# A change to a kernel

A Trainium2 kernel in Tile for eight cores. Each change is traced through the code before it is run; then its result is given, and at the end why.

## The inputs

From the reference program:

~~~python
D_MODEL = 1024
BATCH = 1
SEQ = 512
DEPTH = 1
GRID_W = 64
CTX_LEN = 256
N_MIXERS = 2
EPS = 1e-6
GLA_HEADS = 4
GLA_KDIM = D_MODEL // 2
GLA_VDIM = D_MODEL
GLA_KHEAD = GLA_KDIM // GLA_HEADS
GLA_VHEAD = GLA_VDIM // GLA_HEADS
GLA_GATE_RANK = 16
GLA_GATE_NORM = 16.0
GLA_CHUNK = 64
POOL_WINDOWS = (2, 4, 8, 16)
POOL_GROUP = D_MODEL // len(POOL_WINDOWS)
N_EXPERTS = 16
N_EXPERT_GROUPS = 4
EXPERTS_PER_GROUP = N_EXPERTS // N_EXPERT_GROUPS
TOP_K = 2
D_EXPERT = D_MODEL // 2
kernel_name = 'hybrid_gla_pool_moe_prefix_dit'
_drawn_inputs = setup_float32
def setup_float32(seed: int = 0) -> dict:
    key = jax.random.key(0)
    ks = jax.random.split(key, 24)
    n_gla = len(range(0, DEPTH, N_MIXERS))
    n_pool = len(range(1, DEPTH, N_MIXERS))
    f32 = jnp.float32
    def nrm(k, shape, fan):
        return jax.random.normal(k, shape, f32) * (fan ** -0.5)
    def rnd(k, shape, s):
        return jax.random.normal(k, shape, f32) * s
    return {
        'x': rnd(ks[0], (BATCH, SEQ, D_MODEL), 1.0),
        'c': rnd(ks[1], (BATCH, D_MODEL), 1.0),
        'ctx': rnd(ks[2], (BATCH, CTX_LEN, D_MODEL), 1.0),
        'c_ctx': rnd(ks[3], (D_MODEL,), 1.0),
        'norm1_g': 1.0 + rnd(ks[4], (DEPTH, D_MODEL), 0.02),
        'norm2_g': 1.0 + rnd(ks[5], (DEPTH, D_MODEL), 0.02),
        'w_mod': 0.5 * nrm(ks[6], (DEPTH, D_MODEL, 6 * D_MODEL), D_MODEL),
        'b_mod': rnd(ks[7], (DEPTH, 6 * D_MODEL), 0.02),
        'gla_w_in': nrm(ks[8], (n_gla, D_MODEL, 2 * GLA_KDIM + 2 * GLA_VDIM), D_MODEL),
        'gla_w_gate_a': nrm(ks[9], (n_gla, 2, D_MODEL, GLA_GATE_RANK), D_MODEL),
        'gla_w_gate_b': nrm(ks[10], (n_gla, 2, GLA_GATE_RANK, GLA_KDIM), GLA_GATE_RANK),
        'gla_b_gate': rnd(ks[11], (n_gla, 2, GLA_KDIM), 0.1),
        'gla_norm_g': 1.0 + rnd(ks[12], (n_gla, GLA_VHEAD), 0.02),
        'gla_w_out': nrm(ks[13], (n_gla, GLA_VDIM, D_MODEL), GLA_VDIM),
        'pool_w': nrm(ks[14], (n_pool, len(POOL_WINDOWS), POOL_GROUP, POOL_GROUP), POOL_GROUP),
        'pool_b': rnd(ks[15], (n_pool, len(POOL_WINDOWS), POOL_GROUP), 0.02),
        'pool_scale': 1.0 + rnd(ks[16], (n_pool, D_MODEL), 0.1),
        'w_router': nrm(ks[17], (D_MODEL, N_EXPERTS), D_MODEL),
        'b_router': rnd(ks[18], (N_EXPERTS,), 0.01),
        'w_gate_e': nrm(ks[19], (DEPTH, N_EXPERTS, D_MODEL, D_EXPERT), D_MODEL),
        'w_up_e': nrm(ks[20], (DEPTH, N_EXPERTS, D_MODEL, D_EXPERT), D_MODEL),
        'w_down_e': nrm(ks[21], (DEPTH, N_EXPERTS, D_EXPERT, D_MODEL), D_EXPERT),
        'final_g': 1.0 + rnd(ks[22], (D_MODEL,), 0.02),
    }
def setup_float32(seed=0):
    import zlib
    import numpy as np
    out = dict(_drawn_inputs(seed))
    spreads = {}
    factors = {'c_ctx': 2.894,
     'norm1_g': 3.648,
     'gla_b_gate': 3.54,
     'gla_norm_g': 18.005,
     'final_g': 7.833,
     'norm2_g': 8.0,
     'b_router': 6.634}
    for name, (base, spread) in spreads.items():
        noise = np.random.default_rng([zlib.crc32(name.encode()), seed]).standard_normal(out[name].shape)
        drawn = base * np.exp(spread * noise) if base else spread * noise
        out[name] = jnp.asarray(drawn.astype(out[name].dtype))
    for name, factor in factors.items():
        out[name] = (out[name] * factor).astype(out[name].dtype)
    return out
def setup_inputs():
    return {k: jnp.asarray(v).astype(jnp.bfloat16) for k, v in setup_float32(0).items()}
~~~

## The kernel

This version passes the check below. Parts that the changes do not touch are left out, as marked.

~~~python
import contextlib
import ml_dtypes
import numpy as np
import concourse.bass as bass
from concourse import mybir
F32 = mybir.dt.float32
BF = mybir.dt.bfloat16
U8 = mybir.dt.uint8
I32 = mybir.dt.int32
AF = mybir.ActivationFunctionType
OP = mybir.AluOpType
AX = mybir.AxisListType
# ... lines 13 to 18 left out
def kernel(tc, ins, outs):
    nc = tc.nc
    V, A, P, T, S = nc.vector, nc.scalar, nc.gpsimd, nc.tensor, nc.sync
    out = outs[0]
    with contextlib.ExitStack() as stack:
        sb = stack.enter_context(tc.sbuf_pool(name="sb", bufs=1))
# ... lines 25 to 27 left out
        early = early_cm.__enter__()
        cur = [sb]
        def st(shape, dt, name, tag=None):
            return cur[0].tile(shape, dt, name=name, tag=tag or name)
        def et(shape, dt, name, tag=None):
            return early.tile(shape, dt, name=name, tag=tag or name)
        def bank(dt=F32):
            return ps.tile([128, 512] if dt == F32 else [128, 1024], dt, name="bank", tag="bank")
        def block(*outs_):
            cc = blocks.enter_context(
# ... lines 38 to 40 left out
            def send(dst, src, kw):
                r = sems.pop(0)
                n = cc.remote_dma_broadcast_einops(dst, src, remote_sem=r, **kw)
                return lambda: cc.wait_inc(r, n, acquire=[dst])
            return send
        def exchange(*moves):
            send = block(*[m[0] for m in moves])
            for w in [send(*m) for m in moves]:
                w()
            blocks.close()
        blocks = contextlib.ExitStack()
        AG = dict(repeat="R p f -> S p R f")
        A2A = dict(rearrange="R p S f -> S p R f")
        vc = st([128, 2], BF, "vc")
        S.dma_start(out=vc[:, 0:1], in_=ins["c"][0, :].rearrange("(p o) -> p o", o=1))
        A.dma_start(out=vc[:, 1:2], in_=ins["c_ctx"][:].rearrange("(p o) -> p o", o=1))
        wm = et([128, 6144], BF, "wm")
        S.dma_start(out=wm[:, 0:2048], in_=ins["w_mod"][0, :, 0:2048])
        edram = nc.inline_tensor(np.eye(128, dtype=np.float32), name="keye")
        idf_t = st([128, 128], F32, "idf")
        A.dma_start(out=idf_t[:], in_=edram[:, :])
        idf = idf_t[:]
        vb = st([64, 128], BF, "vb")
        A.preload_act_table_set("natural_log_exp_and_others")
        A.dma_start(out=vb[0:48, :], in_=ins["b_mod"][0, :].rearrange("(k p) -> k p", p=128))
        A.dma_start(out=vb[48:56, :], in_=ins["norm1_g"][0, :].rearrange("(k p) -> k p", p=128))
        A.dma_start(out=vb[56:64, :], in_=ins["norm2_g"][0, :].rearrange("(k p) -> k p", p=128))
        xt = et([128, 6, 1024], BF, "xt")
        S.dma_start(out=xt[:, 2:4, :], in_=ins["x"][0, 0:256, :].rearrange("(t p) d -> p t d", p=128))
        S.dma_start(out=xt[:, 4:6, :], in_=ins["x"][0, 256:512, :].rearrange("(t p) d -> p t d", p=128))
        wcat = et([128, 8, 416], BF, "wcat")
        win = ins["gla_w_in"][0]
        for z in range(2):
            S.dma_start(
                out=wcat[:, :, 16 * z : 16 * z + 16],
                in_=ins["gla_w_gate_a"][0, z].rearrange("(k p) c -> p k c", p=128),
            )
        pid = S.partition_id()
        hd = pid // 2
        half = pid % 2
        onesf_t = st([128, 128], F32, "onesf")
        P.memset(onesf_t[:], 1.0)
        onesf = onesf_t[:]
        idb = st([128, 128], BF, "idb")
        epsb = st([128, 1], F32, "epsb")
        P.memset(epsb[:], EPS)
        oneb = st([128, 1], F32, "oneb")
        P.memset(oneb[:], 1.0)
        wz = st([128, 512], BF, "wz")
        P.memset(wz[:], 0.0)
        def warm(n):
            p = bank()
            for _ in range(n):
                T.matmul(p[:], lhsT=wz[:, 0:128], rhs=wz[:], start=True, stop=True)
        def rsq(o, i, n, scale):
            tmp = st(list(i.shape), F32, n)
            A.activation(tmp[:], i, AF.Ln, bias=epsb[0 : i.shape[0], :], scale=scale)
            A.activation(o, tmp[:], AF.Exp, scale=-0.5)
# ... lines 99 to 101 left out
        A.activation(cs[:], cm[:], AF.Exp, scale=-1.0)
        V.tensor_scalar(cs[:], cs[:], 1.0, None, op0=OP.add)
# ... lines 104 to 107 left out
        V.tensor_tensor(sc[:, :, 1], cs[:], sc[:, :, 0], OP.subtract)
        V.tensor_copy(idb[:], idf)
        warm(7)
        pm = bank()
# ... lines 112 to 120 left out
        V.tensor_reduce(mine1[:], pm[:, 0:64].rearrange("p (f h) -> p f h", h=2), axis=AX.X, op=OP.add)
        every1 = st([128, 9, 32], F32, "every1")
        exchange((every1[:, 0:8, :], mine1[:], AG))
        xT = et([128, 8, 768], BF, "xT")
        ssq = st([128, 6], F32, "ssq")
        junk = st([128, 1024], BF, "junk")
        rst = st([128, 6], F32, "rst")
        def xtrans(t):
            pt = bank(dt=BF)
            for k in range(8):
                T.transpose(pt[:, 128 * k : 128 * k + 128], xt[:, t, 128 * k : 128 * k + 128], idb[:])
            return pt
        def xevac(t, pt, e=None):
            o, i = xT[:, :, 128 * t : 128 * t + 128], pt[:].rearrange("p (k c) -> p k c", k=8)
            if e is A:
                A.copy(o, i)
            else:
                V.tensor_copy(o, i)
        def xsq(t):
            A.activation(junk[:], xt[:, t, :], AF.Square, accum_out=ssq[:, t : t + 1])
        warm(2)
# ... lines 142 to 146 left out
        pv = bank(dt=BF)
        T.transpose(pv[:, 0:64], vb[:], idb[0:64, 0:64])
# ... lines 149 to 151 left out
        V.tensor_copy(
            every1[:, 8, :].rearrange("p (b v) -> p b v", v=2), vbt[:, 0:16].unsqueeze(2).to_broadcast([128, 16, 2])
# ... lines 154 to 158 left out
        warm(3)
        gatew = st([1, 1], F32, "gatew")
        S.dma_start(out=gatew[:], in_=mine1[0:1, 0:1])
        S.dma_start(out=wcat[:, :, 32:160], in_=win[:, bass.ds(hd * 128 + 512, 128)].rearrange("(k p) c -> p k c", p=128))
        S.dma_start(out=xt[:, 0:2, :], in_=ins["ctx"][0].rearrange("(t p) d -> p t d", p=128))
        S.dma_start(out=wcat[:, :, 288:416], in_=win[:, bass.ds(hd * 128, 128)].rearrange("(k p) c -> p k c", p=128))
        S.dma_start(out=wcat[:, :, 160:288], in_=win[:, bass.ds(pid * 128 + 1024, 128)].rearrange("(k p) c -> p k c", p=128))
        wgb = st([64, 128], BF, "wgb")
        for z in range(2):
            for h in range(2):
                S.dma_start(
                    out=wgb[32 * z + 16 * h : 32 * z + 16 * h + 16, :],
                    in_=ins["gla_w_gate_b"][0, z, :, bass.ds(hd * 128, 128)],
                )
        vb2 = st([4, 128], BF, "vb2")
        S.dma_start(out=vb2[0:2, :], in_=ins["gla_b_gate"][0, :, bass.ds(hd * 128, 128)])
        S.dma_start(out=vb2[2:4, :], in_=ins["gla_norm_g"][0].rearrange("(k p) -> k p", p=128))
# ... lines 176 to 180 left out
        S.dma_start(out=selb[:], in_=sbd[:, :])
# ... lines 182 to 184 left out
        S.dma_start(out=msk[:], in_=mdram[:, :].rearrange("p (a b) -> p a b", a=2))
        wr = st([128, 8, 1024], BF, "wr")
        S.dma_start(out=wr[:], in_=win[:, 2048:3072].rearrange("(k p) c -> p k c", p=128))
        S.dma_start(out=wm[:, 2048:6144], in_=ins["w_mod"][0, :, 2048:6144])
        wo = st([128, 8, 1024], BF, "wo")
        S.dma_start(out=wo[:], in_=ins["gla_w_out"][0].rearrange("(k p) c -> p k c", p=128))
        wrt = st([128, 8, 16], BF, "wrt")
        S.dma_start(out=wrt[:], in_=ins["w_router"].rearrange("(k p) c -> p k c", p=128))
        brt = st([64, 16], BF, "brt")
        S.dma_start(out=brt[:], in_=ins["b_router"][:].partition_broadcast(64))
# ... lines 195 to 198 left out
        for p in range(8):
            dc[p, :, 384 + p // 2 : 400 : 4] = 1
        ddram = nc.inline_tensor(dc.astype(ml_dtypes.bfloat16), name="kdispatch")
        dcb = st([64, 400], BF, "dcb")
        S.dma_start(out=dcb[:], in_=ddram[bass.ds(pid, 1)].rearrange("o a b -> (o a) b"))
        tdram = nc.inline_tensor(np.tile((-4.8e-7 * np.arange(16)).astype(np.float32), (64, 1)), name="ktie")
        tie = st([64, 16], F32, "tie")
# ... lines 206 to 213 stand in the diff
            for w, nm in ((w1, "w_gate_e"), (w3, "w_up_e")):
                S.dma_start(
                    out=w[:, g],
                    in_=ins[nm][0, bass.ds(hd + 4 * g, 1), :, bass.ds(half * 256, 256)].rearrange(
                        "o (k p) c -> p (o k) c", p=128
                    ),
                )
        w2 = st([128, 4, 2, 1024], BF, "w2")
        for g in range(4):
            S.dma_start(
                out=w2[:, g],
                in_=ins["w_down_e"][0, bass.ds(hd + 4 * g, 1), bass.ds(half * 256, 256), :].rearrange(
# ... lines 226 to 228 left out
        rsq(rst[:, 2:6], ssq[:, 2:6], "rq0", 1.0 / 1024)
        red1 = st([128, 2, 8, 2], F32, "red1")
        V.tensor_reduce(
            red1[:].rearrange("p j k v -> p (j k v)"), every1[:].rearrange("p r f -> p f r"), axis=AX.X, op=OP.add
        )
        ma = st([128, 8, 2], F32, "ma")
        V.scalar_tensor_tensor(
            ma[:], red1[:, 1], 1.0, vbt[:, 48:56].unsqueeze(2).to_broadcast([128, 8, 2]), op0=OP.add, op1=OP.mult
        )
        sh = red1[:, 0]
# ... lines 239 to 248 stand in the diff
        gz = et([128, 8, 2, 2, 16], BF, "gz")
# ... lines 250 to 255 stand in the diff
            for k in range(8):
                T.matmul(
                    p[0:64, 0:n],
                    lhsT=gw[s][:, k].rearrange("p z h r -> p (z h r)"),
                    rhs=xT[:, k, t0 : t0 + n],
                    start=(k == 0),
                    stop=(k == 7),
                )
            plo[s] = p
        def rbm(s, t0, n):
            if s not in prb:
# ... lines 267 to 279 stand in the diff
            for k in ks:
                A.activation(wh[s][:, k, a:b], wcat[:, k, 32 + a : 32 + b], AF.Copy, scale=ma[:, k, s : s + 1])
        def modlo(s, a, b, k0=0, k1=8):
            for k in range(k0, k1):
                V.scalar_tensor_tensor(
                    wl[s][:, k, a:b],
                    wcat[:, k, 32 + a : 32 + b],
                    ma[:, k, s : s + 1],
                    wh[s][:, k, a:b],
                    op0=OP.mult,
                    op1=OP.subtract,
                )
        def proj_T(cols, s, t0, n, p=None, ks=range(8)):
            p = p or bank()
            for k in ks:
                for i, w in enumerate((wh[s], wl[s])):
                    T.matmul(
                        p[:, 0:n],
                        lhsT=w[:, k, cols : cols + 128],
                        rhs=xT[:, k, t0 : t0 + n],
                        start=(k == 0 and i == 0),
                        stop=(k == 7 and i == 1),
                    )
            return p
# ... lines 304 to 309 stand in the diff
        pb = bank()
        for k in range(8):
            T.matmul(
                pb[0:64, 8:12],
                lhsT=gz[:, k].rearrange("p z h r -> p (z h r)"),
                rhs=shb[:, k].rearrange("p a b -> p (a b)"),
                start=(k == 0),
# ... lines 317 to 322 left out
        V.tensor_tensor(blo[:], bl2[:, :, 0], bl2[:, :, 1], OP.add)
# ... lines 324 to 326 left out
        rsq(rst[:, 0:2], ssq[:, 0:2], "rq1", 1.0 / 1024)
        P.tensor_tensor(wh[1][:], wcat[:, :, 32:288], ma[:, :, 1:2].to_broadcast([128, 8, 256]), OP.mult)
        prb[1], plo[1], pk_lat = bank(), bank(), bank()
# ... lines 330 to 335 left out
        def low2(s, t0, n):
            a, b = t0, t0 + n
            A.activation(lT[:, 0, a:b], low[:, a:b], AF.Identity, bias=blo[:, s : s + 1])
        def low3(s, t0, n):
            a, b = t0, t0 + n
            V.scalar_tensor_tensor(
                lT[:, 1, a:b], low[:, a:b], blo[:, s : s + 1], lT[:, 0, a:b], op0=OP.add, op1=OP.subtract
            )
        low1(*LAT)
        low2(*LAT)
# ... lines 346 to 351 stand in the diff
        modlo(0, 128, 384, 0, 4)
        A.copy(rbc[:, 0:256], prb[1][:, 0:256])
        modhi(0, 128, 384, range(4, 8))
        low1(*CTX)
        modlo(0, 128, 384, 4, 8)
        low2(*CTX)
        low3(*CTX)
        proj_T(0, *LAT, p=pk_lat, ks=range(4, 8))
        pv2 = bank(dt=BF)
        T.transpose(pv2[:, 0:4], vb2[:], idb[0:4, 0:4])
        vbt2 = st([128, 4], F32, "vbt2")
        V.tensor_copy(vbt2[:], pv2[:, 0:4])
        nbg = st([128, 2], F32, "nbg")
        V.tensor_scalar(nbg[:], vbt2[:, 0:2], -1.0, None, op0=OP.mult)
        pzs = []
        for a, b, os_ in ((256, 768, (256, 0)), (0, 256, (0, 512))):
            for d in range(2):
                n = b - a
                pz = bank()
# ... lines 371 to 379 left out
        pb2 = bank()
        for i, a in enumerate((32, 288)):
            for k in range(8):
                T.matmul(
                    pb2[:, 4 * i : 4 * i + 4],
                    lhsT=wcat[:, k, a : a + 128],
# ... lines 386 to 389 left out
        for k in range(8):
            T.matmul(
                pb2[0:4, 128:256],
                lhsT=shb[:, k].rearrange("p a b -> p (a b)"),
                rhs=wcat[:, k, 160:288],
# ... lines 395 to 400 left out
        def logsig(d):
            for d_, o, n, pz in pzs:
                if d_ == d:
                    A.activation(sp[d][:, o : o + n], pz[:, 0:n], AF.Abs, bias=vbt2[:, d : d + 1])
                    A.activation(mz[d][:, o : o + n], pz[:, 0:n], AF.Relu, bias=nbg[:, d : d + 1], scale=-1.0)
            A.activation(sp[d], sp[d], AF.Exp, scale=-1.0)
            A.activation(sp[d], sp[d], AF.Ln, bias=oneb[:])
# ... lines 408 to 416 left out
        V.tensor_tensor(bkq[:], bt[:, :, :, 0], bt[:, :, :, 1], OP.add)
# ... lines 418 to 420 left out
        P.tensor_tensor(wtmp[:], wcat[:, :, 160:288], ma[:, :, 1:2].to_broadcast([128, 8, 128]), OP.mult)
        P.tensor_tensor(wl[1][:, :, 128:256], wtmp[:], wh[1][:, :, 128:256], OP.subtract)
        ppid = P.partition_id()
        own = bass.ds(ppid * 64 + 256, 64)
        xoT = st([128, 8, 64], F32, "xoT")
        P.tensor_copy(xoT[:], xT[:, :, own])
        rob = st([128, 64], F32, "rob")
        P.tensor_copy(rob[:], rbc[:, own])
        ho = st([128, 8, 64], F32, "ho")
        hh = st([128, 8, 64], BF, "hoh")
        hl = st([128, 8, 64], BF, "hol")
        P.tensor_tensor(ho[:], xoT[:], rob[:].unsqueeze(1).to_broadcast([128, 8, 64]), OP.mult)
        P.tensor_tensor(ho[:], ho[:], ma[:, :, 0:1].to_broadcast([128, 8, 64]), OP.mult)
        P.tensor_tensor(ho[:], ho[:], sh[:, :, 0:1].to_broadcast([128, 8, 64]), OP.add)
        P.tensor_copy(hh[:], ho[:])
        P.tensor_tensor(hl[:], ho[:], hh[:], OP.subtract)
        cus, refs, dds, Es = {}, {}, {}, {}
        def gate_scan(d):
            cu = et([128, 769], F32, f"cu{d}")
            P.memset(cu[:, 0:1], 0.0)
            V.tensor_tensor_scan(cu[:, 1:769], mz[d], sp[d], 0.0, op0=OP.add, op1=OP.add)
# ... lines 442 to 446 left out
        def gate_rel(d, eng):
            eng.tensor_tensor(
                mz[d].rearrange("p (c t) -> p c t", t=128),
                cus[d],
                refs[d][:].unsqueeze(2).to_broadcast([128, 6, 128]),
                OP.subtract,
            )
            dd = st([128, 5], F32, f"dd{d}")
            eng.tensor_tensor(dd[:], refs[d][:, 1:6], refs[d][:, 0:5], OP.subtract)
# ... lines 456 to 458 left out
        def gate_exp(d):
# ... lines 460 to 463 left out
            A.activation(l, m, AF.Exp, scale=-sg)
            A.activation(E[:], m[:, la:lb], AF.Exp, scale=sg)
            A.activation(dds[d][:], dds[d][:], AF.Exp, scale=-1.0 / 16)
            Es[d] = E
        def gate_lat(d):
            E, l = Es[d], sp[d]
            ll = 256 if d == 0 else 0
            V.scalar_tensor_tensor(
                l[:, ll : ll + 512], kr[:, 256:768], bkq[:, 0, 0:1], l[:, ll : ll + 512], op0=OP.add, op1=OP.mult
            )
            V.scalar_tensor_tensor(E[:], qr[:], bkq[:, 1, 0:1], E[:], op0=OP.add, op1=OP.mult)
        def gate_ctx(d):
            cl = 0 if d == 0 else 512
            V.scalar_tensor_tensor(
                sp[d][:, cl : cl + 256], kr[:, 0:256], bkq[:, 0, 1:2], sp[d][:, cl : cl + 256], op0=OP.add, op1=OP.mult
# ... lines 479 to 481 left out
        def vmm(p, i, t):
            s = 1 if t < 2 else 0
            for k in range(8):
                for j, w in enumerate((wh[s], wl[s])):
# ... lines 486 to 491 left out
                    )
        def vevac(p, i, t):
            V.scalar_tensor_tensor(
                va[:, t, :],
                p[:, 128 * i : 128 * i + 128],
                rst[:, t : t + 1],
                bvb[:, 1 if t < 2 else 0, :],
# ... lines 499 to 517 stand in the diff
            T.matmul(pbb[:, 128 * s : 128 * s + 128], lhsT=selb[:, 128 * s : 128 * s + 128], rhs=bvr[:], start=True, stop=True)
        logsig(1)
        pvl = bank()
        for i in range(4):
            vmm(pvl, i, 2 + i)
        gate_scan(0)
# ... lines 524 to 540 left out
        pvc = bank()
# ... lines 542 to 549 left out
        for d in range(2):
            sco[d] = et([128, 4, 128], F32, f"so{d}")
            P.memset(sco[d][:], 0.0)
        def scores(d):
            l0 = 256 if d == 0 else 0
            psc = bank()
            for c in range(4):
                T.matmul(
                    psc[:, 128 * c : 128 * c + 128],
                    lhsT=sp[d][:, l0 + 128 * c : l0 + 128 * c + 128],
                    rhs=Es[d][:, 128 * c : 128 * c + 128],
                    start=True,
                    stop=True,
                )
            V.copy_predicated(
                sco[d][:], msk[:, d, :].unsqueeze(1).to_broadcast([128, 4, 128]), psc[:].rearrange("p (c t) -> p c t", c=4)
            )
        def ktrans(d):
            ch = [0, 1, 2, 3, 4] if d == 0 else [5, 4, 3, 2, 1]
            kt = kts[d]
            pk0 = bank()
            p4 = p5[:, 128 * d : 128 * d + 128]
            for i, c in enumerate(ch):
                dst = pk0[:, 128 * i : 128 * i + 128] if i < 4 else p4
                T.transpose(dst, sp[d][:, 128 * c : 128 * c + 128], idf)
            A.copy(kt[:, 0:4, :], pk0[:].rearrange("p (c t) -> p c t", c=4))
            A.copy(kt[:, 4, :], p4)
        def states(d):
            va_idx = [0, 1, 2, 3, 4] if d == 0 else [1, 0, 5, 4, 3]
            pkv = bank()
# ... lines 580 to 584 left out
            U = et([128, 5, 128], F32, f"U{d}", f"cu{d}")
            dd = dds[d]
            dcol = [0, 1, 2, 3, 4] if d == 0 else [4, 3, 2, 1, 0]
            V.tensor_copy(U[:, 0, :], kvp[0])
            for i in range(1, 5):
                V.scalar_tensor_tensor(
# ... lines 591 to 609 stand in the diff
        for d in range(2):
            for c in range(4):
                T.matmul(
                    po[:, 128 * c : 128 * c + 128], lhsT=va[:, 2 + c, 0:128], rhs=sco[d][:, c, :], start=(d == 0 and c == 0), stop=False
                )
        for d in range(2):
# ... lines 616 to 618 left out
                    po[:, 128 * c : 128 * c + 128],
                    lhsT=Ss[d][:, i, :],
                    rhs=Es[d][:, 128 * c : 128 * c + 128],
                    start=False,
                    stop=(d == 1 and i == 3),
                )
# ... lines 625 to 634 stand in the diff
        send(oall[:], osb[:], dict(rearrange="R e (S t) -> S e R t"))()
        V.tensor_copy(every2[:, 8, :], vbt[:, 16:48])
        pm2 = bank()
        for b in range(16, 48):
            T.matmul(
                pm2[:, 2 * b - 32 : 2 * b - 30],
                lhsT=wm[:, 128 * b : 128 * b + 128],
                rhs=sc[:, 0, :],
                start=True,
                stop=True,
            )
        mine2 = st([128, 32], F32, "mine2")
# ... lines 647 to 700 stand in the diff
                T.matmul(
                    plc[0:64, 0:16],
                    lhsT=s2b[:, k, i : i + 1].to_broadcast([128, 64]),
                    rhs=wrt[:, k, :],
# ... lines 705 to 718 stand in the diff
        V.tensor_copy(cE[:], plc[0:64, 0:16])
# ... lines 720 to 734 stand in the diff
        se = st([64, 16], F32, "se")
        V.tensor_tensor(se[:], sg_[:], brp[:], OP.add)
        s4 = se[:].rearrange("p (g e) -> p g e", g=4)
        pr6 = st([64, 4, 6], F32, "pr6")
        V.tensor_tensor(pr6[:, :, 0:2], s4[:, :, 0:2], s4[:, :, 2:4], OP.add)
        V.tensor_tensor(pr6[:, :, 2:5], s4[:, :, 0:3], s4[:, :, 1:4], OP.add)
        V.tensor_tensor(pr6[:, :, 5:6], s4[:, :, 0:1], s4[:, :, 3:4], OP.add)
        gsc = st([64, 4], F32, "gsc")
        V.tensor_reduce(gsc[:], pr6[:], axis=AX.X, op=OP.max)
        gb = st([64, 1], F32, "gb")
        V.tensor_reduce(gb[:], gsc[:], axis=AX.X, op=OP.max)
        V.tensor_scalar(gl_[:, 0:4], gsc[:], gb[:], None, op0=OP.is_ge)
        m1 = st([64, 4], F32, "m1")
        V.tensor_reduce(m1[:], s4, axis=AX.X, op=OP.max)
        e1 = st([64, 4, 4], F32, "e1")
        b4 = lambda ap: ap.unsqueeze(2).to_broadcast([64, 4, 4])
        V.tensor_tensor(e1[:], s4, b4(m1[:]), OP.is_equal)
        V.scalar_tensor_tensor(e1[:], e1[:], -100.0, s4, op0=OP.mult, op1=OP.add)
        m2 = st([64, 4], F32, "m2")
        V.tensor_reduce(m2[:], e1[:], axis=AX.X, op=OP.max)
# ... lines 755 to 758 left out
        V.scalar_tensor_tensor(
            ga[:], sg_[:], 1.0, e1[:].rearrange("p g e -> p (g e)"), op0=OP.mult, op1=OP.mult, accum_out=gs[:]
        )
        V.reciprocal(gs[:], gs[:])
        V.tensor_scalar(gl_[:, 8:24], ga[:], gs[:], None, op0=OP.mult)
        hx = st([64, 8, 128], BF, "hx")
# ... lines 765 to 777 stand in the diff
        T.matmul(pq[0:64, 0:32].rearrange("p (r g) -> p r g", g=4), lhsT=dcb[:, 0:64], rhs=G, start=True, stop=True)
        T.matmul(pq[0:64, 32:64].rearrange("p (r g) -> p r g", g=4), lhsT=dcb[:, 64:128], rhs=G, start=True, stop=True)
        tot = st([64, 2, 4, 4], F32, "tot")
        V.tensor_copy(tot[:], pq[0:64, 32:64].rearrange("p (h r g) -> p h g r", h=2, g=4))
        zs = st([64, 16], F32, "zs")
        P.memset(zs[:], 0.0)
        inc = st([64, 2, 17], F32, "inc")
        P.memset(inc[:], 0.0)
        for h in range(2):
            V.tensor_tensor_scan(
                inc[:, h, 1:17], tot[:, h].rearrange("p g r -> p (g r)"), zs[:], 0.0, op0=OP.add, op1=OP.add
            )
        sl = st([64, 2, 4, 4], F32, "sl")
        V.tensor_tensor(
# ... lines 792 to 794 left out
            OP.add,
        )
        cnt = st([1, 2, 4], I32, "cnt")
        V.tensor_scalar(cnt[:, :, 0:2], inc[0:1, :, 4:9:4], 1.0, None, op0=OP.add)
        V.tensor_tensor(sl[:], sl[:], G.rearrange("p (h r) g -> p h r g", h=2), OP.mult)
        V.tensor_scalar(cnt[:, :, 2:4], inc[0:1, :, 8:13:4], -1.0, 257.0, op0=OP.mult, op1=OP.add)
        slot = st([64, 8], F32, "slot")
        V.tensor_reduce(slot[:], sl[:].rearrange("p h r g -> p (h r) g"), axis=AX.X, op=OP.add)
# ... lines 803 to 805 left out
        P.memset(hsm[:], 0.0)
        P.memset(gbc[:], 0.0)
        hs = [st([128, 8, 258], BF, f"hs{h}") for h in range(2)]
        for h in range(2):
            ph = bank()
            for r in range(4):
                R = 4 * h + r
# ... lines 813 to 819 stand in the diff
        ghd = st([64, 8], F32, "ghd")
        V.tensor_reduce(ghd[:], gsel[:], axis=AX.X, op=OP.add)
        gbt = st([64, 8, 128], BF, "gbt")
        V.tensor_copy(gbt[:], ghd[:].unsqueeze(2).to_broadcast([64, 8, 128]))
        regs = [[T.shape_register(4 * h + g) for g in range(4)] for h in range(2)]
        _, vals = nc.values_load_multi_w_load_instructions(
# ... lines 826 to 833 left out
        for h in range(2):
            pg = bank()
            for r in range(4):
                T.matmul(pg[:, 0:256], lhsT=gbt[:, 4 * h + r, :], rhs=Pt[:, 4 * h + r, :], start=(r == 0), stop=(r == 3))
            A.copy(gbc[:, h, 1:257], pg[:, 0:256])
# ... lines 839 to 843 left out
        def up(h, f):
            pa, pb_ = bank(), bank()
# ... lines 846 to 860 left out
        def down(h, bs):
            for b in bs:
                p = bank()
# ... lines 864 to 869 left out
                            start=(f == 0),
                            stop=(f == 1),
                        )
                g2 = red2[:, 3, b : b + 1]
                if b % 2:
                    V.tensor_scalar(obs[:, h, b, :], p[:, 1:257], g2, None, op0=OP.mult)
# ... lines 876 to 888 stand in the diff
                for r in range(8):
                    T.matmul(
                        pf[:, 0:128],
                        lhsT=rb[:, h, r, 128 * c : 128 * c + 128],
                        rhs=idb[:],
                        start=(r == 0),
                        stop=(r == 7),
                    )
                if c:
# ... lines 898 to 981 stand in the diff
~~~

## The check

Each version is built for the chip and then run in the instruction-level simulator with its race detector on. The run must end, and the outputs must be finite and agree with the reference within bounds. A version can fail by a data race, a semaphore race, a deadlock, NaN or inf, wrong values, a read of memory that it has not written, or a refusal by the build. The simulator fills memory that was never written with NaN and refuses most reads of bytes that still belong to an earlier tile. Tile gives a tile its slot at its first write; tiles of one tag take their slots in the order in which the code first writes them, while other ready work may be reordered; a deadlock over slots is found when the kernel is built. The race detector takes semaphore waits and drains, with what follows from them, as order. Queue order serves between TensorE's matmuls and transposes, except in the row-tile case below; on another engine it does not order a compute instruction's write after an earlier compute instruction's read, whatever the distance. It also counts as data races, when nothing orders them, two engines on one PSUM bank and 32-partition quadrant, reads included; two matmuls from different row tiles of one tiling mode into one bank and quadrant; and two Pool instructions in which different Q7 cores both read or both write the same 16 partitions, the cores being counted from each operand's start partition. A wait on an engine's compute instruction covers its earlier compute instructions. Most reads of SBUF or PSUM bytes last written under another tensor's name are refused, padding included.

## Change 1, to the kernel above

~~~diff
--- before.py
+++ after.py
@@ -206,8 +206,8 @@
         S.dma_start(out=tie[:], in_=tdram[:, :])
         brp = st([64, 16], F32, "brp")
         P.tensor_tensor(brp[:], brt[:], tie[:], OP.add)
-        fgr = st([64, 128], BF, "fgr")
-        S.dma_start(out=fgr[:], in_=ins["final_g"][bass.ds(pid * 128, 128)].partition_broadcast(64))
+        fgr = st([128, 128], BF, "fgr")
+        S.dma_start(out=fgr[:], in_=ins["final_g"][bass.ds(pid * 128, 128)].partition_broadcast(128))
         w1 = st([128, 4, 8, 256], BF, "w1")
         w3 = st([128, 4, 8, 256], BF, "w3")
         for g in range(4):
@@ -239,10 +239,14 @@
         gw = [et([128, 8, 2, 2, 16], BF, f"gw{s}") for s in range(2)]
         for s in range(2):
             gt_ = et([128, 8, 32], F32, f"gt{s}")
-            V.tensor_tensor(gt_[:], wcat[:, :, 0:32], ma[:, :, s : s + 1].to_broadcast([128, 8, 32]), OP.mult)
             g4 = gt_[:].rearrange("p k (z r) -> p k z r", z=2)
-            V.tensor_copy(gw[s][:, :, :, 0, :], g4)
-            V.tensor_tensor(gw[s][:, :, :, 1, :], g4, gw[s][:, :, :, 0, :], OP.subtract)
+            hv = (slice(0, 4), slice(4, 8)) if s == 0 else (slice(0, 8),)
+            for v in hv:
+                V.tensor_tensor(gt_[:, v], wcat[:, v, 0:32], ma[:, v, s : s + 1].to_broadcast([128, v.stop - v.start, 32]), OP.mult)
+            for v in hv:
+                V.tensor_copy(gw[s][:, v, :, 0, :], g4[:, v])
+            for v in hv:
+                V.tensor_tensor(gw[s][:, v, :, 1, :], g4[:, v], gw[s][:, v, :, 0, :], OP.subtract)
         shb = st([128, 8, 2, 2], BF, "shb")
         V.tensor_copy(shb[:, :, :, 0], sh)
         V.tensor_tensor(shb[:, :, :, 1], sh, shb[:, :, :, 0], OP.subtract)
@@ -250,6 +254,10 @@
         P.memset(gz[:], 0.0)
         P.tensor_copy(gz[:, :, :, 0, :], wcat[:, :, 0:32].rearrange("p k (z r) -> p k z r", z=2))
         rbc = et([128, 768], F32, "rbc")
+        rhl = st([128, 2, 6], BF, "rhl")
+        def rsplit(a, b):
+            V.tensor_copy(rhl[:, 0, a:b], rst[:, a:b])
+            V.tensor_tensor(rhl[:, 1, a:b], rst[:, a:b], rhl[:, 0, a:b], OP.subtract)
         plo, prb = {}, {}
         def zlow(s, t0, n):
             p = plo.get(s) or bank()
@@ -267,13 +275,14 @@
                 prb[s] = bank()
             for i in range(n // 128):
                 t = t0 // 128 + i
-                T.matmul(
-                    prb[s][:, 128 * i : 128 * i + 128],
-                    lhsT=rst[:, t : t + 1].to_broadcast([128, 128]),
-                    rhs=idf,
-                    start=True,
-                    stop=True,
-                )
+                for j in range(2):
+                    T.matmul(
+                        prb[s][:, 128 * i : 128 * i + 128],
+                        lhsT=rhl[:, j, t : t + 1].to_broadcast([128, 128]),
+                        rhs=idb[:],
+                        start=(j == 0),
+                        stop=(j == 1),
+                    )
         wh = [et([128, 8, 384], BF, "whl"), et([128, 8, 256], BF, "whc")]
         wl = [et([128, 8, 384], BF, "wll"), et([128, 8, 256], BF, "wlc")]
         def modhi(s, a, b, ks=range(8)):
@@ -304,6 +313,7 @@
         LAT, CTX = (0, 256, 512), (1, 0, 256)
         zlow(*LAT)
         modhi(0, 0, 128)
+        rsplit(2, 6)
         modlo(0, 0, 128)
         rbm(*LAT)
         A.copy(rbc[:, 256:768], prb[0][:])
@@ -346,6 +356,7 @@
         xevac(0, ptc[0])
         xevac(1, ptc[1])
         low3(*LAT)
+        rsplit(0, 2)
         rbm(*CTX)
         zlow(*CTX)
         modhi(0, 128, 384, range(0, 4))
@@ -499,19 +510,23 @@
                 op0=OP.mult,
                 op1=OP.add,
             )
-        def mm_dmajor(w, hi, lo):
-            pp_ = [bank(), bank()]
-            order = [(hi, b, k) for kh in (0, 4) for b in range(8) for k in range(kh, kh + 4)]
-            order += [(lo, b, k) for b in range(8) for k in range(8)]
-            for h, b, k in order:
-                T.matmul(
-                    pp_[b // 4][:, 64 * (b % 4) : 64 * (b % 4) + 64],
+        def mmd(banks, w, order):
+            first, last = {}, {}
+            for j, (h, b, k) in enumerate(order):
+                first.setdefault(b // 4, j)
+                last[b // 4] = j
+            return [
+                lambda j=j, h=h, b=b, k=k: T.matmul(
+                    banks[b // 4][:, 64 * (b % 4) : 64 * (b % 4) + 64],
                     lhsT=w[:, k, 128 * b : 128 * b + 128],
                     rhs=h[:, k, :],
-                    start=(h is hi and k == 0 and b % 4 == 0),
-                    stop=(h is lo and k == 7 and b % 4 == 3),
-                )
-            return [p[:, 0:256].rearrange("p (k t) -> p k t", k=4) for p in pp_]
+                    start=(first[b // 4] == j),
+                    stop=(last[b // 4] == j),
+                )
+                for j, (h, b, k) in enumerate(order)
+            ]
+        def blk(p):
+            return p[:, 0:256].rearrange("p (k t) -> p k t", k=4)
         modlo(1, 0, 128)
         pbb = bank()
         for s in range(2):
@@ -591,19 +606,11 @@
                     U[:, i, :], U[:, i - 1, :], dd[:, dcol[i - 1] : dcol[i - 1] + 1], kvp[i], op0=OP.mult, op1=OP.add
                 )
                 A.activation(Ss[d][:, i - 1, :], U[:, i, :], AF.Copy, scale=dd[:, dcol[i] : dcol[i] + 1])
-        prr = mm_dmajor(wr, hh, hl)
         p5 = bank()
         scores(0)
-        rr = st([128, 8, 64], F32, "rr")
-        for i in range(2):
-            V.tensor_scalar(rr[:, 4 * i : 4 * i + 4], prr[i], -40.0, None, op0=OP.max)
+        scores(1)
         ktrans(0)
         ktrans(1)
-        scores(1)
-        sr = st([128, 8, 64], F32, "sr")
-        A.activation(sr[:], rr[:], AF.Exp, scale=-1.0)
-        A.activation(sr[:], sr[:], AF.Ln, bias=oneb[:])
-        A.activation(sr[:], sr[:], AF.Exp, scale=-1.0)
         states(0)
         states(1)
         po = bank()
@@ -625,10 +632,6 @@
         osb = et([128, 512], F32, "osb", "qr")
         osc = float(128 ** -0.5)
         A.activation(osb[:], po[:], AF.Copy, scale=osc)
-        V.tensor_tensor(sr[:], sr[:], rr[:], OP.mult)
-        srv = sr[:].rearrange("p (h v) t -> p h v t", v=2)
-        for v in range(2):
-            V.tensor_scalar(srv[:, :, v, :], srv[:, :, v, :], vbt2[:, 2 + v : 3 + v], None, op0=OP.mult)
         oall = st([128, 8, 64], F32, "oall")
         every2 = st([128, 9, 32], F32, "every2")
         send = block(oall[:], every2[:, 0:8, :])
@@ -647,54 +650,81 @@
         V.tensor_reduce(mine2[:], pm2[:, 0:64].rearrange("p (f h) -> p f h", h=2), axis=AX.X, op=OP.add)
         send(every2[:, 0:8, :], mine2[:], AG)()
         blocks.close()
-        warm(7)
         early_cm.__exit__(None, None, None)
         cur[0] = stack.enter_context(tc.sbuf_pool(name="late", bufs=1, reuse_waits="tile"))
         late = cur[0]
+        pr = [bank(), bank()]
+        rmm = mmd(pr, wr, [(h, b, k) for bs in (range(0, 4), range(4, 8)) for h in (hh, hl) for b in bs for k in range(8)])
+        for m in rmm[0:96]:
+            m()
+        rr = st([128, 8, 64], F32, "rr")
+        sr = st([128, 8, 64], F32, "sr")
+        og = st([128, 8, 64], F32, "og")
         osq = st([128, 8, 64], F32, "osq")
+        HV = (slice(0, 4), slice(4, 8))
+        def sigm(v):
+            A.activation(sr[:, v], rr[:, v], AF.Exp, scale=-1.0)
+            A.activation(sr[:, v], sr[:, v], AF.Ln, bias=oneb[:])
+            A.activation(sr[:, v], sr[:, v], AF.Exp, scale=-1.0)
+        V.tensor_scalar(rr[:, HV[0]], blk(pr[0]), -40.0, None, op0=OP.max)
         A.activation(osq[:], oall[:], AF.Square)
-        V.tensor_tensor(sr[:], sr[:], oall[:], OP.mult)
+        sigm(HV[0])
+        oav = oall[:].rearrange("p (h v) t -> p h v t", v=2)
+        ogv = og[:].rearrange("p (h v) t -> p h v t", v=2)
+        for v in range(2):
+            V.tensor_scalar(ogv[:, :, v, :], oav[:, :, v, :], vbt2[:, 2 + v : 3 + v], None, op0=OP.mult)
+        V.tensor_tensor(og[:, HV[0]], og[:, HV[0]], rr[:, HV[0]], OP.mult)
         pss = bank()
         oqv = osq[:].rearrange("p (h v) t -> p h v t", v=2)
         for v in range(2):
             T.matmul(pss[:, 0:256].rearrange("p (h t) -> p h t", h=4), lhsT=onesf, rhs=oqv[:, :, v, :], start=(v == 0), stop=(v == 1))
         rsn = st([128, 256], F32, "rsn")
         rsq(rsn[:], pss[:, 0:256], "rqn", 1.0 / 256)
-        warm(6)
-        red2 = st([128, 4, 8], F32, "red2")
-        V.tensor_reduce(red2[:].rearrange("p j k -> p (j k)"), every2[:].rearrange("p r f -> p f r"), axis=AX.X, op=OP.add)
+        for m in rmm[96:128]:
+            m()
         rsnb = rsn[:].rearrange("p (h t) -> p h t", h=4).unsqueeze(2).to_broadcast([128, 4, 2, 64])
         gt = st([128, 8, 64], F32, "gt")
         gh = st([128, 8, 64], BF, "gth")
         gl = st([128, 8, 64], BF, "gtl")
-        for i in (0, 2):
-            V.tensor_tensor(
-                gh[:].rearrange("p (h v) t -> p h v t", v=2)[:, i : i + 2], srv[:, i : i + 2], rsnb[:, i : i + 2], OP.mult
-            )
-        P.tensor_tensor(gt[:].rearrange("p (h v) t -> p h v t", v=2), srv, rsnb, OP.mult)
+        V.tensor_scalar(rr[:, HV[1]], blk(pr[1]), -40.0, None, op0=OP.max)
+        sigm(HV[1])
+        for i, v in enumerate(HV):
+            if i:
+                V.tensor_tensor(og[:, v], og[:, v], rr[:, v], OP.mult)
+            V.tensor_tensor(ogv[:, 2 * i : 2 * i + 2], ogv[:, 2 * i : 2 * i + 2], rsnb[:, 2 * i : 2 * i + 2], OP.mult)
+            V.tensor_tensor(gh[:, v], og[:, v], sr[:, v], OP.mult)
+            P.tensor_tensor(gt[:, v], og[:, v], sr[:, v], OP.mult)
+            V.tensor_tensor(gl[:, v], gt[:, v], gh[:, v], OP.subtract)
+        red2 = st([128, 4, 8], F32, "red2")
+        V.tensor_reduce(red2[:].rearrange("p j k -> p (j k)"), every2[:].rearrange("p r f -> p f r"), axis=AX.X, op=OP.add)
         a2 = st([128, 8], F32, "a2")
         V.scalar_tensor_tensor(a2[:], red2[:, 2], 1.0, vbt[:, 56:64], op0=OP.add, op1=OP.mult)
         s2b = st([128, 8, 2], BF, "s2b")
         V.tensor_copy(s2b[:, :, 0], red2[:, 1])
         V.tensor_tensor(s2b[:, :, 1], red2[:, 1], s2b[:, :, 0], OP.subtract)
-        V.tensor_tensor(gl[:], gt[:], gh[:], OP.subtract)
         shp = st([128, 1], F32, "shp")
         P.tensor_copy(shp[:], red2[:, 1, bass.ds(ppid, 1)])
-        py = mm_dmajor(wo, gh, gl)
+        py = [bank(), bank()]
+        for m in mmd(py, wo, [(h, b, k) for k0 in (0, 4) for h in (gh, gl) for b in range(8) for k in range(k0, k0 + 4)]):
+            m()
+        py = [blk(p) for p in py]
         x1 = st([128, 8, 64], F32, "x1")
         t1 = st([128, 8, 64], F32, "t1")
         t1h = st([128, 8, 64], BF, "t1h")
         t1l = st([128, 8, 64], BF, "t1l")
         sq = st([128, 8, 64], F32, "sq2")
-        HV = (slice(0, 4), slice(4, 8))
         for v in HV:
             for b in range(v.start, v.stop):
                 V.scalar_tensor_tensor(x1[:, b], py[b // 4][:, b % 4], red2[:, 0, b : b + 1], xoT[:, b], op0=OP.mult, op1=OP.add)
-            V.tensor_tensor(t1[:, v], x1[:, v], a2[:, v].unsqueeze(2).to_broadcast([128, 4, 64]), OP.mult)
+            ab = a2[:, v].unsqueeze(2).to_broadcast([128, 4, 64])
+            V.tensor_tensor(t1h[:, v], x1[:, v], ab, OP.mult)
+            P.tensor_tensor(t1[:, v], x1[:, v], ab, OP.mult)
             A.activation(sq[:, v], x1[:, v], AF.Square)
-            A.copy(t1h[:, v], t1[:, v])
         for v in HV:
             V.tensor_tensor(t1l[:, v], t1[:, v], t1h[:, v], OP.subtract)
+        x1p = st([128, 8, 128], BF, "x1p")
+        P.memset(x1p[:], 0.0)
+        P.tensor_copy(x1p[:, :, bass.ds((ppid % 2) * 64, 64)], x1[:])
         pl, pls, plc = bank(), bank(), bank()
         for k in range(8):
             for i in range(2):
@@ -705,14 +735,14 @@
                     start=(k == 0 and i == 0),
                     stop=(k == 7 and i == 1),
                 )
-        pt2 = bank(dt=BF)
+        pt2 = [bank(dt=BF), bank(dt=BF)]
         for v in HV:
             for k in range(v.start, v.stop):
                 T.matmul(pls[0:64, 0:1], lhsT=sq[:, k, :], rhs=onesf[:, 0:1], start=(k == 0), stop=(k == 7))
             for k in range(v.start, v.stop):
                 T.matmul(pl[0:64, 0:16], lhsT=t1h[:, k, :], rhs=wrt[:, k, :], start=(k == 0), stop=False)
             for k in range(v.start, v.stop):
-                T.transpose(pt2[0:64, 128 * k : 128 * k + 128], t1h[:, k, :], idb[:])
+                T.transpose(pt2[k // 4][0:64, 128 * (k % 4) : 128 * (k % 4) + 128], t1h[:, k, :], idb[:])
         for k in range(8):
             T.matmul(pl[0:64, 0:16], lhsT=t1l[:, k, :], rhs=wrt[:, k, :], start=False, stop=(k == 7))
         cE = st([64, 16], F32, "cE")
@@ -720,15 +750,15 @@
         r2 = st([64, 1], F32, "r2")
         rsq(r2[:], pls[0:64, 0:1], "n2q", 1.0 / 1024)
         hsend = st([64, 8, 128], BF, "hsend")
-        pt2v = pt2[0:64, :].rearrange("p (k c) -> p k c", k=8)
+        pt2 = [p[0:64, 0:512].rearrange("p (k c) -> p k c", k=4) for p in pt2]
         gl_ = st([64, 24], BF, "gl_")
         P.memset(gl_[:], 0.0)
         sg_ = st([64, 16], F32, "sg_")
         V.scalar_tensor_tensor(sg_[:], pl[0:64, 0:16], r2[:], cE[:], op0=OP.mult, op1=OP.add)
         V.tensor_scalar(sg_[:], sg_[:], -80.0, None, op0=OP.max)
         A.activation(sg_[:], sg_[:], AF.Exp, scale=-1.0)
-        A.activation(hsend[:, 0:4], pt2v[:, 0:4], AF.Copy, scale=r2[:])
-        V.tensor_scalar(hsend[:, 4:8], pt2v[:, 4:8], r2[:], None, op0=OP.mult)
+        A.activation(hsend[:, 0:4], pt2[0], AF.Copy, scale=r2[:])
+        V.tensor_scalar(hsend[:, 4:8], pt2[1], r2[:], None, op0=OP.mult)
         A.preload_act_table_set("silu_and_others")
         V.tensor_scalar(sg_[:], sg_[:], 1.0, None, op0=OP.add)
         V.reciprocal(sg_[:], sg_[:])
@@ -765,13 +795,12 @@
         galo = st([64, 8, 4], BF, "galo")
         galt = st([64, 8, 16], BF, "galt")
         exchange((hx[:], hsend[:], A2A), (galo[:], gl_[:, 0:4], AG), (galt[:], gl_[:, 8:24], AG))
-        x1b = st([128, 8, 64], BF, "x1b")
-        A.copy(x1b[:], x1[:])
+        warm(8)
         ptx = bank(dt=BF)
         for k in range(8):
-            T.transpose(ptx[0:64, 128 * k : 128 * k + 128], x1b[:, k, :], idb[:])
-        xsend = st([64, 8, 128], BF, "xsend")
-        A.copy(xsend[:], ptx[0:64, :].rearrange("p (k c) -> p k c", k=8))
+            T.transpose(ptx[:, 128 * k : 128 * k + 128], x1p[:, k, :], idb[:])
+        xsend = st([128, 8, 128], BF, "xsend")
+        A.copy(xsend[:], ptx[:].rearrange("p (k c) -> p k c", k=8))
         warm(2)
         pq = bank()
         G = galo[:]
@@ -813,7 +842,7 @@
                 V.tensor_scalar(Pt[:, R, :], dcb[:, 128:384], slot[:, R : R + 1], None, op0=OP.is_equal)
                 T.matmul(ph[:, 0:256], lhsT=hx[:, R, :], rhs=Pt[:, R, :], start=(r == 0), stop=(r == 3))
             A.activation(hsm[:, h, 1:257], ph[:, 0:256], AF.Identity, bias=shp[:])
-        x1r = st([64, 8, 128], BF, "x1r")
+        x1r = st([128, 8, 128], BF, "x1r")
         exchange((hs[0][:], hsm[:, 0, :], AG), (hs[1][:], hsm[:, 1, :], AG), (x1r[:], xsend[:], A2A))
         gsel = st([64, 8, 16], F32, "gsel")
         V.tensor_tensor(gsel[:], galt[:], dcb[:, 384:400].unsqueeze(1).to_broadcast([64, 8, 16]), OP.mult)
@@ -876,13 +905,12 @@
                 else:
                     A.activation(obs[:, h, b, :], p[:, 1:257], AF.Copy, scale=g2)
         fs = st([128, 2, 2, 128], BF, "fs")
-        x2 = st([64, 2, 4, 128], F32, "x2")
-        xs = st([64, 2, 520], BF, "xs")
-        fall = st([64, 2, 8, 520], BF, "fall")
-        ssq2 = st([64, 2, 4], F32, "ssq2")
-        ssf = st([64, 2, 4], F32, "ssf")
-        rf = st([64, 2, 4], F32, "rf")
-        fo = sb.tile([64, 8, 8, 128], BF, name="fo", tag="wr")
+        xs = st([128, 2, 260], BF, "xs")
+        fall = st([128, 2, 8, 260], BF, "fall")
+        ssq2 = st([128, 2, 2], F32, "ssq2")
+        ssf = st([128, 2, 2], F32, "ssf")
+        rf = st([128, 2, 2], F32, "rf")
+        fo = sb.tile([128, 8, 8, 128], BF, name="fo", tag="wr")
         def sumranks(h):
             for c in range(2):
                 pf = bank()
@@ -898,84 +926,70 @@
                     A.copy(fs[:, h, c], pf[:, 0:128])
                 else:
                     V.tensor_copy(fs[:, h, c], pf[:, 0:128])
-        def unsort(h):
-            ssv = ssq2[:, h]
-            fb = fgr[:].unsqueeze(1).to_broadcast([64, 2, 128])
-            xh = x2[:, h]
-            for i in (0, 2):
-                pu = bank()
-                for r in (i, i + 1):
-                    for c in range(2):
-                        T.matmul(
-                            pu[0:64, 128 * (r - i) : 128 * (r - i) + 128],
-                            lhsT=Ps[:, 4 * h + r, c, :],
-                            rhs=fs[:, h, c, :],
-                            start=(c == 0),
-                            stop=(c == 1),
-                        )
-                V.tensor_tensor(
-                    xh[:, i : i + 2],
-                    pu[0:64, 0:256].rearrange("p (r d) -> p r d", r=2),
-                    x1r[:, 4 * h + i : 4 * h + i + 2, :],
-                    OP.add,
-                )
-                P.tensor_tensor(
-                    xs[:, h, 128 * i : 128 * i + 256].rearrange("p (r d) -> p r d", r=2), xh[:, i : i + 2], fb, OP.mult
-                )
-                for r in (i, i + 1):
-                    if i == 0:
-                        A.activation(junkA[:], xh[:, r], AF.Square, accum_out=ssv[:, r : r + 1])
-                    else:
-                        V.scalar_tensor_tensor(
-                            junk[0:64, 0:128], xh[:, r], 1.0, xh[:, r], op0=OP.mult, op1=OP.mult, accum_out=ssv[:, r : r + 1]
-                        )
-            V.tensor_copy(xs[:, h, 512:516], ssv)
-            V.tensor_tensor(xs[:, h, 516:520], ssv, xs[:, h, 512:516], OP.subtract)
+        def residual(h):
+            pu = [bank(), bank()]
+            for i in range(2):
+                for j in range(2):
+                    T.matmul(pu[i][:, 0:128], lhsT=idb[:], rhs=x1r[:, 4 * h + 2 * i + j, :], start=(j == 0), stop=False)
+            return pu
+        def unsort(h, pu):
+            for c in range(2):
+                for i in range(2):
+                    T.matmul(
+                        pu[i][:, 0:128],
+                        lhsT=Ps[:, c, 4 * h + 2 * i : 4 * h + 2 * i + 2, :].rearrange("p r t -> p (r t)"),
+                        rhs=fs[:, h, c, :],
+                        start=False,
+                        stop=(c == 1),
+                    )
+            for i in range(2):
+                A.activation(junkA[:], pu[i][:, 0:128], AF.Square, accum_out=ssq2[:, h, i : i + 1])
+                V.tensor_tensor(xs[:, h, 128 - 128 * i : 256 - 128 * i], pu[1 - i][:, 0:128], fgr[:], OP.mult)
+            V.tensor_copy(xs[:, h, 256:258], ssq2[:, h])
+            V.tensor_tensor(xs[:, h, 258:260], ssq2[:, h], xs[:, h, 256:258], OP.subtract)
         def finish(h):
             V.tensor_reduce(
-                ssf[:, h], fall[:, h, :, 512:520].rearrange("p s (i r) -> p r s i", i=2), axis=AX.XY, op=OP.add
+                ssf[:, h], fall[:, h, :, 256:260].rearrange("p s (i r) -> p r s i", i=2), axis=AX.XY, op=OP.add
             )
             rsq(rf[:, h], ssf[:, h], f"rqf{h}", 1.0 / 1024)
-            for r in (0, 2, 1, 3):
-                o = fo[:, 4 * h + r]
-                i_ = fall[:, h, :, 128 * r : 128 * r + 128]
-                sc1 = rf[:, h, r : r + 1]
-                if r == 2:
-                    A.activation(o, i_, AF.Copy, scale=sc1)
+            for i, q in ((0, S), (1, A)):
+                o = fo[:, 2 * h + i]
+                x_ = fall[:, h, :, 128 * i : 128 * i + 128]
+                sc1 = rf[:, h, i : i + 1]
+                if i:
+                    A.activation(o[:, 0:3], x_[:, 0:3], AF.Copy, scale=sc1)
+                    V.tensor_scalar(o[:, 3:8], x_[:, 3:8], sc1, None, op0=OP.mult)
                 else:
-                    V.tensor_scalar(o, i_, sc1, None, op0=OP.mult)
-            for r, q in ((0, S), (2, A)):
-                a = 256 * h + 64 * r
-                q.dma_start(
-                    out=out[0, a : a + 128, :].rearrange("(r t) d -> t r d", t=64),
-                    in_=fo[:, 4 * h + r : 4 * h + r + 2].rearrange("p r s d -> p r (s d)"),
-                )
-        junkA = st([64, 128], BF, "junkA")
+                    V.tensor_scalar(o, x_, sc1, None, op0=OP.mult)
+                a = 256 * h + 128 * i
+                q.dma_start(out=out[0, a : a + 128, :], in_=o.rearrange("p s d -> p (s d)"))
+        junkA = st([128, 128], BF, "junkA")
         up(0, 0)
         up(0, 1)
         send = block(rb[:, 0], fall[:, 0], rb[:, 1], fall[:, 1])
         up(1, 0)
         pp = bank(dt=BF)
-        for R in range(8):
-            for c in range(2):
-                o = (2 * R + c) * 64
+        for c in range(2):
+            for R in range(8):
+                o = (8 * c + R) * 64
                 T.transpose(pp[:, o : o + 64], Pt[:, R, 128 * c : 128 * c + 128], idb[0:64, 0:64])
-        Ps = st([128, 8, 2, 64], BF, "Ps")
-        V.tensor_copy(Ps[:], pp[:].rearrange("p (r c t) -> p r c t", r=8, c=2))
+        Ps = st([128, 2, 8, 64], BF, "Ps")
+        V.tensor_copy(Ps[:], pp[:].rearrange("p (c r t) -> p c r t", r=8, c=2))
         down(0, range(8))
         send(rb[:, 0], obs[:, 0], A2A)()
         up(1, 1)
         A.preload_act_table_set("natural_log_exp_and_others")
         sumranks(0)
         down(1, range(0, 3))
-        unsort(0)
+        unsort(0, residual(0))
         send(fall[:, 0], xs[:, 0], AG)()
         down(1, range(3, 8))
         send(rb[:, 1], obs[:, 1], A2A)()
         warm(6)
         finish(0)
+        pu1 = residual(1)
         sumranks(1)
-        unsort(1)
+        unsort(1, pu1)
         send(fall[:, 1], xs[:, 1], AG)()
         blocks.close()
         finish(1)
~~~

### Trace

1. Inventory, in diff order.
   - fgr grows to 128 partitions.
   - The gw[0] build is split into two k halves.
   - New tile rhl (sb, BF, [128,2,6]) and rsplit. rbm becomes two bf16 matmuls per 128-column slice of prb.
   - rsplit(2, 6) and rsplit(0, 2) are called.
   - mm_dmajor becomes mmd (a list of lambdas) plus blk.
   - prr, rr and sr leave the states phase, and scores(1) moves ahead of ktrans.
   - After the early pool closes: rr, sr and og in late, banks pr, and gt/gh/gl in halves.
   - t1h comes from VectorE and t1 from Pool. New tile x1p. pt2 becomes two banks.
   - xsend and x1r get 128 partitions. warm(7) and warm(6) go, and warm(8) appears.
   - The tail: xs, fall, ssq2, ssf, rf, fo, Ps and junkA are reshaped. residual is new, and unsort and finish are rewritten.

2. gw halves. For s=0, v=0:4 then 4:8, and `v.stop - v.start` is 4. gt_[:, v], g4[:, v] and gw[s][:, v, :, 0, :] all have 4x2x16 free elements. The two halves cover k 0..7, and for s=1 the single slice covers 8. All of gw is written before zlow reads it.

3. rbm. Is rhl written before it is read? `rsq(rst[:, 2:6]...)` precedes rsplit(2,6), which precedes rbm(*LAT) with t=2..5. `rsq(rst[:, 0:2]...)` precedes rsplit(0,2), which precedes rbm(*CTX) with t=0,1. The operands are legal: the stationary operand is a bf16 broadcast column and idb is bf16.
   Flags: slice i=0 has j=0 with start and j=1 adding. Slice i=1, j=0 starts again and clears the whole bank's bits, as the Trainium skill's PSUM page says of `first_mm`. Slice 0's group is already complete, so only bits are lost and the data stays. j=1 of slice 1 then finds its own columns' bits set and adds. The last slice (i=3 for LAT, i=1 for CTX) behaves alike. The value is hi+lo of rst, with relative error near 2^-17, the same order as the hh/hl split downstream.

4. mmd for wr. The order has 128 entries: j=0..31 hh with b 0..3, 32..63 hl with b 0..3, 64..95 hh with b 4..7, 96..127 hl with b 4..7. first = {0:0, 1:64}; last = {0:63, 1:127}. `rmm[0:96]` completes pr[0] and leaves pr[1] open. The pss matmuls go to another bank and so leave pr[1]'s bits alone. rmm[96:128] then closes it, before `blk(pr[1])` is read.
   Within a bank, b=1's first matmul has start False; its columns' bits were cleared at j=0, so it overwrites. The lambdas bind j, h, b and k by default arguments, so there is no late binding.

5. mmd for wo. k0=0: gh then gl over b 0..7, k 0..3; then k0=4. first[0]=0 and first[1]=16. Entry 32 (gl, b=0, k=0) adds. last falls in the final gl pass: 111 for bank 0, 127 for bank 1. The sum covers all k and both parts.

6. Are hh, hl and wr still alive at the later rmm? They come from `st` while cur[0] is sb, so the early exit does not touch them. fo takes the tag "wr" and is first written in finish(0), after every wr read, so the slot is released in time. vbt2, oall and every2 are also in sb. rr, sr, og and x1p are created after cur[0] becomes late, and each is written before it is read.

7. Gate algebra. Old: sigmoid(rr)·rr·g·oall·rsn. New: og = oall·g; og[HV0] times rr; then, for i=0, times rsnb[:, 0:2], which is og[:, 0:4]; gh = og·sr. For i=1 the multiply by rr is inside `if i:`, after rr[:, HV[1]] is written and sigm(HV[1]) issued. Each half is multiplied by rr once. gt on Pool reads SBUF tiles only, and gl subtracts gh from gt after both are written. Equal.

8. t1h and t1. Both are x1·ab; the Pool operands are SBUF. t1l = t1 - t1h restores the remainder. sq is unchanged.

9. x1p. `P.memset(x1p[:], 0.0)`, then a Pool copy into columns (ppid%2)*64 .. +64. For core 0 that is 0..63, for core 5 it is 64..127; the end never passes 128. Both instructions cover 128 partitions, so each Q7 core meets only its own 16. The write-after-write is on one named tile, which Tile orders. The operand is a register-offset SBUF destination, with the same kind of expression as `half`.
   The transposes write ptx[:, 128k..], 8·128·2 = 2048 bytes, one bank. On core R, xsend therefore carries tokens at rows 64(R%2).. and zeros elsewhere.

10. pt2. k//4 selects the bank, k%4 the 128-column block. ScalarE reads pt2[0] and VectorE reads pt2[1], in separate banks. The views [64,4,128] match hsend halves.

11. residual and unsort. x1r[:, R, :] came from core R with rows 64(R%2).. filled. For h=1, i=0: R=4 fills rows 0..63 and R=5 rows 64..127, so two identity matmuls give 128 tokens. j=0 starts and j=1 adds. unsort then adds c=0,1 with start=False on the same columns of pu[i], with no other `start` into that bank between, since the banks are held tiles.
   Ps is [slot, c, R, t]; the transposes use o=(8c+R)*64, last 15·64=960, ending at 1024. lhsT merges (r t) to 128 columns, in the same order as j·64+t.

12. PSUM reads in unsort: i=0 has ScalarE on pu[0] and VectorE on pu[1]; i=1 swaps them. Could the swap collide? VectorE may reach pu[0] while ScalarE is still there, but Tile serializes same-bank accesses of two engines within a tensor. xs placement: i=0 writes 128:256 from pu[1], i=1 writes 0:128 from pu[0]. Correct. Only one PSUM input per VectorE instruction.

13. finish. Columns 256:258 hold the high parts, 258:260 the low; "(i r)" with i=2 matches, giving ssf[:, h] of [128,2]. o is fo[:, 2h+i], [128,8,128]; ScalarE writes blocks 0..2 and VectorE 3..7. Output row 256h+128i+p is token 64(4h+2i+j)+t. Complete for a = 0, 128, 256, 384.

14. Bank slots. One new stretch is py (2) with plc, pls, pl and two pt2: at most 7, and py needs none of the others in order to drain. In the tail, pu1 (2) plus two pf: 4, and pf drains into fs without waiting for pu1. The bank count itself is in left-out lines; a PSUM partition has 8. Removing prr lowers pressure in the states phase, and scores(1) coming earlier only releases its bank sooner. No cycle is seen.

15. Space. sb loses 4 KiB of rr and sr and gains rhl. late gains rr, sr, og and x1p (8 KiB) and loses x1b, x2 and half of xs and fall (over 14 KiB). It shrinks.

16. Leftover names: srv, prr, x2 and x1b have no printed reader left. junkA, HV and blk are bound before their calls. The exchanges keep their count and waits; fall[:, h] is [128,8,260] against xs[:, h] of [128,260], and x1r matches xsend for A2A.

17. Weighing: no fault was found. The riskiest new access is the dynamic-offset Pool write into x1p, closed by the preceding full memset and the `% 2) * 64` bound. Next is the accumulation carried from residual into unsort, closed by start only at j==0. The forecast is a pass, with residual doubt over left-out lines and the builder's treatment of the dynamic destination.

Verdict before the run: it passes the check (chance of passing: 86 in 100).

### Result

The version passed the check.

## Why change 1 passed

A near version was refused by the build:

~~~text
ValueError: Not enough space for pool "early" with 102.5625 kb per partition, max_allocated=0 in MemoryType.SB. There was 96.71875 kb per partition left
Pool allocated at kernel.py:28
~~~

From that version to this one:

~~~diff
--- before.py
+++ after.py
@@ -638,4 +638,20 @@
         send(oall[:], osb[:], dict(rearrange="R e (S t) -> S e R t"))()
         V.tensor_copy(every2[:, 8, :], vbt[:, 16:48])
+        pm2 = bank()
+        for b in range(16, 48):
+            T.matmul(
+                pm2[:, 2 * b - 32 : 2 * b - 30],
+                lhsT=wm[:, 128 * b : 128 * b + 128],
+                rhs=sc[:, 0, :],
+                start=True,
+                stop=True,
+            )
+        mine2 = st([128, 32], F32, "mine2")
+        V.tensor_reduce(mine2[:], pm2[:, 0:64].rearrange("p (f h) -> p f h", h=2), axis=AX.X, op=OP.add)
+        send(every2[:, 0:8, :], mine2[:], AG)()
+        blocks.close()
+        early_cm.__exit__(None, None, None)
+        cur[0] = stack.enter_context(tc.sbuf_pool(name="late", bufs=1, reuse_waits="tile"))
+        late = cur[0]
         pr = [bank(), bank()]
         rmm = mmd(pr, wr, [(h, b, k) for bs in (range(0, 4), range(4, 8)) for h in (hh, hl) for b in bs for k in range(8)])
@@ -667,17 +683,4 @@
         for m in rmm[96:128]:
             m()
-        pm2 = bank()
-        for b in range(16, 48):
-            T.matmul(
-                pm2[:, 2 * b - 32 : 2 * b - 30],
-                lhsT=wm[:, 128 * b : 128 * b + 128],
-                rhs=sc[:, 0, :],
-                start=True,
-                stop=True,
-            )
-        mine2 = st([128, 32], F32, "mine2")
-        early_cm.__exit__(None, None, None)
-        cur[0] = stack.enter_context(tc.sbuf_pool(name="late", bufs=1, reuse_waits="tile"))
-        late = cur[0]
         rsnb = rsn[:].rearrange("p (h t) -> p h t", h=4).unsqueeze(2).to_broadcast([128, 4, 2, 64])
         gt = st([128, 8, 64], F32, "gt")
@@ -692,8 +695,4 @@
             V.tensor_tensor(gh[:, v], og[:, v], sr[:, v], OP.mult)
             P.tensor_tensor(gt[:, v], og[:, v], sr[:, v], OP.mult)
-            if i == 0:
-                V.tensor_reduce(mine2[:], pm2[:, 0:64].rearrange("p (f h) -> p f h", h=2), axis=AX.X, op=OP.add)
-                send(every2[:, 0:8, :], mine2[:], AG)()
-                blocks.close()
             V.tensor_tensor(gl[:, v], gt[:, v], gh[:, v], OP.subtract)
         red2 = st([128, 4, 8], F32, "red2")
~~~

The easiest place to break was SBUF space. `st` allocates from `cur[0]`, which is `sb` until `cur[0] = stack.enter_context(tc.sbuf_pool(name="late", ...))`. An `sb` tile occupies its bytes alongside `early`; a `late` tile is created only after `early_cm.__exit__(None, None, None)`.

The near version ran the exit after `for m in rmm[96:128]:`. By then `rr`, `sr`, `og` and `osq` had been named in `sb` (8·64·4 = 2048 bytes per partition each, 8 KiB together), with `rsn` and the `tmp` inside `rsq` (256·4 = 1 KiB each). That is 10 KiB more beside `early`. The message gives 102.5625 KiB wanted and 96.71875 left, a shortfall of 5.84375.

In this version the exit and the switch to `late` stand before `pr = [bank(), bank()]`, so those 10 KiB fall in `late`. By the same figures 106.71875 would be left, about 4.16 KiB spare. That figure is inferred from the printed shapes; no run prints it. `mine2` is in `sb` in both versions.

The limit comes from the message and the placement from the code. The pm2 matmuls read `wm`, an `early` tile, and they moved up ahead of the exit; the `mine2` reduction, its send and `blocks.close()` moved up too, although in the near version they came after the exit. Hardware behaviour was not run.

The trace in hindsight. The forecast was right. Steps 6 and 15 decided it: `rr`, `sr`, `og` and `x1p` are made after `cur[0]` becomes `late`, and `sb` loses 4 KiB. Recounted, `late` gains 4 × 2 KiB = 8 KiB and loses 1024 + 4096 + 1040 + 8320 = 14480 bytes, so "over 14 KiB" holds. The matmul positions 63, 127, 16 and 111 also hold.

One line of step 13 is too wide: ScalarE writes blocks 0..2 and VectorE 3..7 only for i=1, while for i=0 VectorE writes all eight blocks. The output is complete either way. 

Step 15 formed no total, only differences, and step 17 ranked the `x1p` write as riskiest although space was the tight resource. Step 14 rested on the unprinted bank count; the pass settles that the build finds no slot deadlock. It also settles the doubt over the dynamic Pool destination, for the build and the simulator only.

To carry over. When tile allocations or a pool's exit move, check which pool `cur[0]` names at each `st` call, and add up in bytes what then lives beside the pool still open.
